# A change to a kernel

A Trainium2 kernel in Tile for eight cores. Each change is traced through the code before it is run; then its result is given, and at the end why.

## The inputs

From the reference program:

~~~python
D_MODEL = 1024
BATCH = 1
SEQ = 256
DEPTH = 2
HEAD_DIM = 64
MOBA_HEADS = 8
DSA_HEADS = 8
MOBA_BLOCK = 256
MOBA_TOPK = 3
MOBA_QCHUNK = 32
DSA_TOPK = 256
DSA_QBLOCK = 128
IDX_HEADS = 4
IDX_DIM = 64
REL_BUCKETS = 32
REL_MAX_DIST = 1024
MLA_HEADS = 16
MLA_Q_RANK = 384
MLA_KV_RANK = 256
MLA_NOPE = 64
MLA_ROPE = 32
MLA_V = 64
MLA_QK = MLA_NOPE + MLA_ROPE
MLA_QBLOCK = 128
ROPE_BASE = 10000.0
D_FF_DENSE = 2816
N_EXPERTS = 8
TOP_K = 2
D_FF_EXPERT = 3584
EPS = 1e-6
EVEN_IN_SIZES = [MOBA_HEADS * HEAD_DIM] * 3 + [DSA_HEADS * HEAD_DIM] * 3 + [IDX_HEADS * IDX_DIM, IDX_DIM, IDX_HEADS]
D_IN_EVEN = sum(EVEN_IN_SIZES)
ODD_IN_SIZES = [MLA_Q_RANK, MLA_KV_RANK, MLA_ROPE]
D_IN_ODD = sum(ODD_IN_SIZES)
kernel_name = "hybrid_moba_dsa_mla_moe"
_drawn_inputs = setup_float32
def setup_float32(seed: int = 0) -> dict:
    key = jax.random.key(0)
    ks = iter(jax.random.split(key, 40))
    f32 = jnp.float32
    def w(shape, fan_in):
        return jax.random.normal(next(ks), shape, f32) * (fan_in ** -0.5)
    def gain(shape):
        return 1.0 + 0.1 * jax.random.normal(next(ks), shape, f32)
    NE = (DEPTH + 1) // 2
    NO = DEPTH // 2
    return {
        "x": jax.random.normal(next(ks), (BATCH, SEQ, D_MODEL), f32),
        "rel_bias": 0.5 * jax.random.normal(next(ks), (REL_BUCKETS, MOBA_HEADS + DSA_HEADS), f32),
        "mix_norm_e": gain((NE, D_MODEL)),
        "w_in_e": w((NE, D_MODEL, D_IN_EVEN), D_MODEL),
        "moba_q_norm": gain((NE, HEAD_DIM)),
        "moba_k_norm": gain((NE, HEAD_DIM)),
        "dsa_q_norm": gain((NE, HEAD_DIM)),
        "dsa_k_norm": gain((NE, HEAD_DIM)),
        "w_out_e": w((NE, (MOBA_HEADS + DSA_HEADS) * HEAD_DIM, D_MODEL), (MOBA_HEADS + DSA_HEADS) * HEAD_DIM),
        "ffn_norm_e": gain((NE, D_MODEL)),
        "w_gate_e": w((NE, D_MODEL, D_FF_DENSE), D_MODEL),
        "w_up_e": w((NE, D_MODEL, D_FF_DENSE), D_MODEL),
        "w_down_e": w((NE, D_FF_DENSE, D_MODEL), D_FF_DENSE),
        "mix_norm_o": gain((NO, D_MODEL)),
        "w_in_o": w((NO, D_MODEL, D_IN_ODD), D_MODEL),
        "q_a_norm": gain((NO, MLA_Q_RANK)),
        "kv_a_norm": gain((NO, MLA_KV_RANK)),
        "w_uq": w((NO, MLA_Q_RANK, MLA_HEADS * MLA_QK), MLA_Q_RANK),
        "w_ukv": w((NO, MLA_KV_RANK, MLA_HEADS * (MLA_NOPE + MLA_V)), MLA_KV_RANK),
        "mla_q_norm": gain((NO, MLA_QK)),
        "mla_k_norm": gain((NO, MLA_QK)),
        "w_out_o": w((NO, MLA_HEADS * MLA_V, D_MODEL), MLA_HEADS * MLA_V),
        "ffn_norm_o": gain((NO, D_MODEL)),
        "w_router": w((NO, D_MODEL, N_EXPERTS), D_MODEL),
        "b_router": 0.01 * jax.random.normal(next(ks), (NO, N_EXPERTS), f32),
        "w_gate_o": w((NO, N_EXPERTS, D_MODEL, D_FF_EXPERT), D_MODEL),
        "w_up_o": w((NO, N_EXPERTS, D_MODEL, D_FF_EXPERT), D_MODEL),
        "w_down_o": w((NO, N_EXPERTS, D_FF_EXPERT, D_MODEL), D_FF_EXPERT),
    }
def setup_float32(seed=0):
    import zlib
    import numpy as np
    out = dict(_drawn_inputs(seed))
    spreads = {}
    factors = {}
    for name, (base, spread) in spreads.items():
        noise = np.random.default_rng([zlib.crc32(name.encode()), seed]).standard_normal(out[name].shape)
        drawn = base * np.exp(spread * noise) if base else spread * noise
        out[name] = __import__('jax').numpy.asarray(drawn.astype(out[name].dtype))
    for name, factor in factors.items():
        out[name] = (out[name] * factor).astype(out[name].dtype)
    return out
def setup_inputs():
    return {k: jnp.asarray(v).astype(jnp.bfloat16) for k, v in setup_float32(0).items()}
~~~

## The kernel

This version passes the check below. Parts that the changes do not touch are left out, as marked.

~~~python
import math
import ml_dtypes
import numpy as np
import concourse.bass as bass
import concourse.tile as tile
from concourse import mybir
BF = mybir.dt.bfloat16
F32 = mybir.dt.float32
AF = mybir.ActivationFunctionType
ALU = mybir.AluOpType
AX = mybir.AxisListType
EPS = 1e-6
NEG = -30000.0
GROUPS = [list(range(8))]
CORES = ("core_a", "core_b", "hbm")
def input_shard_spec():
    return {
        "w_gate_e": (None, None, CORES),
        "w_up_e": (None, None, CORES),
        "w_down_e": (None, CORES, None),
        "w_uq": (None, None, CORES),
        "w_ukv": (None, None, CORES),
        "w_gate_o": (None, CORES, None, None),
        "w_up_o": (None, CORES, None, None),
        "w_down_o": (None, CORES, None, None),
    }
def _bucket(d):
    n = np.maximum(d, 0)
    nf = np.maximum(n, 1).astype(np.float32)
    large = 16 + (np.log(nf / np.float32(16)) / np.float32(math.log(64)) * 16).astype(np.int32)
    return np.where(n < 16, n, np.minimum(large, 31))
def _consts():
    i = np.arange(128)
    ident = np.eye(128)
    anti = np.eye(128)[::-1]
    tri = (i[:, None] < i[None, :]).astype(float)
    ones = np.ones((128, 128))
    causal = np.where(i[None, :] > i[:, None], NEG, 0.0)
    bd = np.zeros((128, 128))
    bd[:64, :64] = 1 / 64
    bd[64:, 64:] = 1 / 64
    cb = np.concatenate([ident, anti, tri, ones, causal, bd], 1).astype(ml_dtypes.bfloat16)
    tok = (np.arange(2)[:, None, None] * 128 + np.arange(16)[None, :, None] + np.arange(8)[None, None, :] * 16).reshape(32, 8)
    ct = np.where(np.arange(256)[None, None, :] > tok[:, :, None], -1e30, 0.0).reshape(32, 2048).astype(ml_dtypes.bfloat16)
    iota1 = np.tile(np.arange(1, 257)[None], (128, 1))
    freqs = np.float32(10000.0) ** (-np.arange(16, dtype=np.float32) / 16)
    pos = np.arange(256, dtype=np.float32)
    ang = (pos[:, None] * freqs).astype(np.float32)
    c, s = np.cos(ang), np.sin(ang)
# ... lines 50 to 55 left out
    sel = np.tile(np.eye(32), (4, 1))
# ... lines 57 to 62 left out
def kernel(tc, ins, outs):
    nc = tc.nc
    V, S, G, T, SY = nc.vector, nc.scalar, nc.gpsimd, nc.tensor, nc.sync
# ... lines 66 to 71 left out
    u_dram = nc.dram_tensor("u_scratch", [2, 384], BF)
    with (
        tc.tile_pool(name="big", bufs=18) as big,
        tc.tile_pool(name="keep", bufs=1) as keep,
        tc.tile_pool(name="psum", bufs=8, space=bass.MemoryType.PSUM) as psp,
    ):
        wk0_cm = tc.tile_pool(name="wa", bufs=1)
# ... lines 79 to 83 left out
        def W(name):
            return big.tile([128, 4096], BF, tag="w", name=name)
        def P1(name, dt=F32):
            return psp.tile([128, 512 if dt == F32 else 1024], dt, tag="b", name=name)
        def mm(o, l, r, first, last):
            return T.matmul(o, l, r, start=first, stop=last)
        a1 = W("a1")
# ... lines 91 to 98 left out
        cb = keep.tile([128, 768], BF, name="cb")
        S.dma_start(out=cb[:], in_=cb_d[:])
        for t in range(2):
            SY.dma_start(out=x_sb[:, t, :], in_=x_src[t * 128:(t + 1) * 128, :])
        rb = wk0.tile([33, 2], BF, name="rb")
        rb_src = ins["rel_bias"].rearrange("b (g h) -> b g h", g=2)
        oh = wk0.tile([33, 384], BF, name="oh")
        V.memset(rb[:], 1.0)
        cf = keep.tile([128, 736], F32, name="cf")
        grow = wk0.tile([64, 128], BF, name="grow")
        V.memset(grow[:], 0.0)
        grow0 = wk0.tile([8, 128], BF, name="grow0")
        S.dma_start(out=grow0[:], in_=ins["mix_norm_e"][0].rearrange("(k p) -> k p", p=128))
        S.dma_start(out=oh[:], in_=oh_d[:])
        grow1 = wk0.tile([2, 128], BF, name="grow1")
        for i, (a, b) in enumerate((("moba_q_norm", "dsa_q_norm"), ("moba_k_norm", "dsa_k_norm"))):
            G.dma_start(out=grow1[i:i + 1, 0:64], in_=ins[a][0:1, :])
            G.dma_start(out=grow1[i:i + 1, 64:128], in_=ins[b][0:1, :])
        G.dma_start(out=cf[:], in_=cf_d[:])
        ident, anti, tri, ones, causal, bd64 = (cb[:, i * 128:(i + 1) * 128] for i in range(6))
        identf = cf[:, 0:128]
        iota1 = cf[:, 128:384]
        csT = cf[:, 384:640]
        dup = cf[:, 640:704]
        sel4 = cf[:, 704:736]
        wi_t = W("wi")
        wi = wi_t[:, 0:2592].rearrange("p (k c) -> p k c", k=8)
        w_in = ins["w_in_e"][0].rearrange("(k p) c -> p k c", p=128)
        for g in range(2):
            SY.dma_start(out=rb[0:32, g:g + 1], in_=rb_src[:, g, bass.ds(pid, 1)])
        SY.dma_start(out=wi, in_=w_in[:, :, 3072:3396])
# ... lines 130 to 138 left out
        ctab = wk0.tile([32, 256], BF, name="ctab")
        SY.dma_start(out=ctab[:], in_=ct_d[:, bass.ds(pid * 256, 256)])
# ... lines 141 to 146 left out
        xo = keep.tile([32, 1024], BF, name="xo", tag="sh2k")
        SY.dma_start(out=xo[:], in_=x_src[bass.ds(pid * 32, 32), :])
# ... lines 149 to 154 left out
        wr = keep.tile([128, 8, 8], BF, name="wr")
        G.dma_start(out=wr[:], in_=ins["w_router"][0].rearrange("(k p) e -> p k e", p=128))
        br = keep.tile([32, 8], BF, name="br")
        G.dma_start(out=br[:], in_=ins["b_router"][0:1, :].broadcast_to([32, 8]))
        def after(dma, name):
            tc.add_manual_dep(dma.ins, name, mybir.DependencyInfo(mybir.DependencyClass.Sync, mybir.DependencyReason.DATA), reason="weight window")
# ... lines 161 to 163 left out
        mg, mu, md = [], [], []
        chunks = [(l, n_, c) for c in range(7) for l, n_ in ((mg, "mg"), (mu, "mu"))] + [(md, "md", c) for c in range(8)]
        def load_chunks(n, gate=None):
            for i in range(n):
                lst, nm, c = chunks.pop(0)
                t = W(f"{nm}{c}")
                if nm == "md":
                    v = t[:, 0:3584].rearrange("p (q d) -> p q d", q=14)
                    src_ = wd_src[:, (c % 2) * 14:(c % 2) * 14 + 14, (c // 2) * 256:(c // 2) * 256 + 256]
                else:
                    v = t[:].rearrange("p (k f) -> p k f", k=8)
                    src_ = (wg_src if nm == "mg" else wu_src)[:, :, c * 512:(c + 1) * 512]
                dma = SY.dma_start(out=v, in_=src_)
                if gate is not None:
                    after(dma, gate.ins.name)
                lst.append(v)
        oT_all = keep.tile([128, 8, 32], BF, name="oT_all", tag="oTa")
        h1_all = keep.tile([128, 8, 256], BF, name="h1_all", tag="s4a")
        rs1 = keep.tile([128, 256], BF, name="rs1")
        c_all_t = keep.tile([128, 2048], BF, name="c_all", tag="s4b")
        c_all = c_all_t[:, 0:1536].rearrange("p (m t) -> p m t", m=6)
        hall = keep.tile([128, 2, 1024], BF, name="hall", tag="s4h")
        call = keep.tile([128, 2, 16], BF, name="call")
        zero = keep.tile([128, 128], BF, name="zero")
        G.memset(zero[:], 0.0)
        wk5 = keep.tile([128, 8, 128], BF, name="wk5")
        G.memset(wk5[:, :, 32:64], 0.0)
        wuqx = keep.tile([128, 3, 2, 128], BF, name="wuqx")
        gq96 = keep.tile([128, 1], F32, name="gq96")
        caus2 = keep.tile([128, 128], BF, name="caus2")
        xoT = keep.tile([128, 8, 32], F32, name="xoT", tag="rA")
        def exchange(o, i, kind, pattern, stream, **sizes):
            kw = {kind: pattern}
            if sizes:
                kw["sizes"] = sizes
            if kind == "reduce":
                kw["op"] = ALU.add
            tcx = tc.collective(
                replica_groups=GROUPS, shared_outs=[o], shared_ins=[i] if kind == "reduce" else [], sems=1, stream=stream)
            with tcx as cc:
                (recv,) = cc.sems
                inc = cc.remote_dma_broadcast_einops(o, i, remote_sem=recv, **kw)
                cc.wait_inc(recv, inc, acquire=[o], acquire_for_writing=[i] if kind == "reduce" else [])
        if True:
            wk = wk0
            zz = wk.tile([128, 256], BF, name="zz")
# ... lines 210 to 215 left out
            gT0 = wk.tile([128, 8], F32, name="gT0")
            V.tensor_copy(out=gT0[:], in_=pg0[:, 0:8])
            ssx = wk.tile([128, 2], F32, name="ssx")
            junk = a3[:, 0:1024]
            junk2 = a3[:, 1024:2048]
            epst = keep.tile([128, 1], F32, name="epst")
# ... lines 222 to 233 left out
            u_sb = wk.tile([2, 384], BF, name="u_sb")
            S.activation(u_sb[:], pu[0:2, 0:384], AF.Copy)
            SY.dma_start(out=u_dram[:], in_=u_sb[:])
            hank = wk.tile([128, 2, 256], BF, name="hank")
# ... lines 238 to 242 left out
            ho = wk.tile([128, 2, 8, 32], BF, name="ho")
# ... lines 244 to 246 left out
            lnx = wk.tile([128, 2], F32, name="lnx")
            rsx = wk.tile([128, 2], F32, name="rsx")
            S.activation(lnx[:], ssx[:], AF.Ln, bias=epst[:], scale=1.0 / 1024)
            S.activation(rsx[:], lnx[:], AF.Exp, scale=-0.5)
            dg = wk.tile([128, 2, 3, 128], BF, name="dg")
# ... lines 252 to 259 left out
            S.activation(rsrow, prs[0:64, 0:256], AF.Copy)
            pik = P1("pik")
            for hl, hT in ((0, hTh), (1, hTl)):
                for k in range(8):
                    mm(pik[0:64, 0:256], wi[:, k, 256:320], hT[:, k, :], hl == 0 and k == 0, hl == 1 and k == 7)
            piq = P1("piq")
            for h in range(4):
                for hl in range(2):
                    for k in range(8):
                        mm(piq[0:64, h * 32:(h + 1) * 32], wi[:, k, h * 64:(h + 1) * 64], ho[:, hl, k, :], hl == 0 and k == 0, hl == 1 and k == 7)
            piw = P1("piw")
            for h in range(4):
                for hl in range(2):
                    for k in range(8):
                        mm(piw[h * 32:(h + 1) * 32, 0:1], ho[:, hl, k, :], wi[:, k, 320 + h:321 + h], hl == 0 and k == 0, hl == 1 and k == 7)
            ikf = wi_t[0:64, 3584:4096].bitcast(F32)
            ikh = wk.tile([64, 256], BF, name="ikh")
            ikl = wk.tile([64, 256], BF, name="ikl")
            V.tensor_tensor(ikf, pik[0:64, 0:256], rsrow, ALU.mult)
            S.activation(ikh[:], ikf, AF.Copy)
            V.tensor_tensor(ikl[:], ikf, ikh[:], ALU.subtract)
            iqh = wk.tile([64, 128], BF, name="iqh")
            iql = wk.tile([64, 128], BF, name="iql")
            S.activation(iqh[:], piq[0:64, 0:128], AF.Copy)
            V.tensor_tensor(iql[:], piq[0:64, 0:128], iqh[:], ALU.subtract)
            iw = wk.tile([128, 1], F32, name="iw")
            V.tensor_copy(out=iw[:], in_=piw[:, 0:1])
            psx = P1("psx")
            mm(psx[:, 0:256], iqh[:], ikh[:], True, False)
            mm(psx[:, 0:256], iql[:], ikh[:], False, False)
            mm(psx[:, 0:256], iqh[:], ikl[:], False, True)
            rl = wk.tile([128, 256], F32, name="rl")
            V.tensor_scalar(rl[:], psx[:, 0:256], 0.0, iw[:], ALU.max, ALU.mult)
            psm = P1("psm")
            mm(psm[0:32, 0:256], sel4, rl[:], True, False)
            mm(psm[0:32, 0:256], ident[0:32, 0:32], ctab[:], False, True)
            sc = [wk.tile([32, 256], F32, name=f"sc{i}") for i in range(2)]
            m8 = wk.tile([32, 8], F32, name="m8")
# ... lines 298 to 302 left out
            mown = wk.tile([32, 256], BF, name="mown")
            mask_i = V.tensor_scalar(mown[:], src_, -2e38, NEG, ALU.is_ge, ALU.mult)
            tc.keep_in_program_order(mask_i)
            maskb = wk.tile([128, 2, 256], BF, name="maskb")
            exchange(maskb[:], mown[:], "repeat", "R (j u) f -> S (R u) j f", "xm", j=2)
            def load_rows(src, name, n):
                t = W(name)
                v = t[:, 0:n * src.shape[-1]].rearrange("p (k c) -> p k c", k=n)
                return t, v
# ... lines 312 to 340 left out
            gT1 = wk.tile([128, 2], F32, name="gT1")
            S.activation(gT1[:], pg1[:, 0:2], AF.Copy)
            gq8 = wk.tile([128, 1], F32, name="gq8")
            G.tensor_scalar(gq8[:], gT1[:, 0:1], 0.125, None, ALU.mult)
            vee = wk.tile([128, 2], F32, name="vee")
# ... lines 346 to 361 left out
            lnq = wk.tile([128, 512], F32, name="lnq")
# ... lines 363 to 375 left out
            v_sb = wk.tile([128, 2, 128], BF, name="v_sb")
# ... lines 377 to 380 left out
            gT = keep.tile([128, 64], F32, name="gT")
# ... lines 382 to 391 left out
            after(SY.dma_start(out=wo_v[0][:, 0:2], in_=src_o[:, 0:2, :]), mask_i.ins.name)
            def load_woo(g_i):
                after(SY.dma_start(out=wo_v[0][:, 2:4], in_=src_o[:, 2:4, :]), g_i.ins.name)
                after(SY.dma_start(out=wo_v[1], in_=src_o[:, 4:8, :]), g_i.ins.name)
            pl_dst = keep.tile([128, 256], BF, name="oTp", tag="oTsend")
            def attention(pool, heads, oTp, tag, rq=None):
                po = P1("po" + tag)
                segs = [[P1(f"pl{tag}{hi}{t}")[:, 0:128 * (t + 1)] for t in range(2)] for hi in range(2)]
                nmx = pool.tile([128, 2, 2], F32, name=f"nmx{tag}")
                sm = pool.tile([128, 2, 2], F32, name=f"sm{tag}")
                rc = pool.tile([128, 2, 2], F32, name=f"rc{tag}")
                pfs = [wuu_t[:, 1088 + hi * 768:1856 + hi * 768].bitcast(F32) if tag == "o" else a3[:, 2048 + hi * 768:2816 + hi * 768].bitcast(F32) for hi in range(2)]
                pbs = [pool.tile([128, 384], BF, name=f"pb{tag}{hi}") for hi in range(2)]
                for hi, (q, k, extra, vf) in enumerate(heads):
                    for t in range(2):
                        ex = extra(t)
                        mm(segs[hi][t], q[:, t * 128:(t + 1) * 128], k[:, 0:128 * (t + 1)], True, not ex)
                        for i, (l, r_, c0) in enumerate(ex):
                            mm(segs[hi][t][:, c0:], l, r_, False, i == len(ex) - 1)
                for t in range(2):
                    for hi in range(2):
                        V.tensor_reduce(nmx[:, hi, t:t + 1], segs[hi][t], AX.X, ALU.max, negate=True)
                        if rq is not None:
                            r1 = rq[:, hi * 2 + t:hi * 2 + t + 1]
                            V.tensor_tensor(nmx[:, hi, t:t + 1], nmx[:, hi, t:t + 1], r1, ALU.mult)
                        kw = {} if rq is None else {"scale": r1}
                        cs_ = slice(t * 128, t * 128 + 128 * (t + 1))
                        S.activation(pfs[hi][:, cs_], segs[hi][t], AF.Exp, bias=nmx[:, hi, t:t + 1], accum_out=sm[:, hi, t:t + 1], **kw)
                for t in range(2):
                    for hi in range(2):
                        cs_ = slice(t * 128, t * 128 + 128 * (t + 1))
                        V.reciprocal(rc[:, hi, t:t + 1], sm[:, hi, t:t + 1])
                        V.tensor_scalar(pbs[hi][:, cs_], pfs[hi][:, cs_], rc[:, hi, t:t + 1], None, ALU.mult)
                pts = []
                for hi in range(2):
                    ptp = P1(f"pt{tag}{hi}", BF)
                    for i in range(3):
                        T.transpose(ptp[:, i * 128:(i + 1) * 128], pbs[hi][:, i * 128:(i + 1) * 128], ident)
                    pts.append(ptp)
                for hi, (q, k, extra, vf) in enumerate(heads):
                    pt = pool.tile([128, 384], BF, name=f"ptb{tag}{hi}")
                    if hi == 0:
                        S.activation(pt[:], pts[hi][:, 0:384], AF.Copy)
                    else:
# ... lines 436 to 441 left out
                    if hi == 1:
                        if tag == "o":
                            load_chunks(2, i_)
                        else:
                            load_woo(i_)
            def ex_m(t):
                return [(anti, hank[:, 0, 128 - t * 128:256], 0)]
            def ex_d(t):
                return [(anti, hank[:, 1, 128 - t * 128:256], 0), (ident, maskb[:, t, 0:128 * (t + 1)], 0)]
            attention(wk, [
# ... lines 452 to 456 left out
        def out_proj(wk, o_all, wts, resT, name):
            pw = P1("pw" + name)
            for m in range(8):
                for k in range(8):
                    mm(pw[:, m * 32:(m + 1) * 32], wts[k][:, m * 128:(m + 1) * 128], o_all[:, k, :], k == 0, k == 7)
            xn = keep.tile([128, 8, 32], F32, name="xn" + name, tag="rB")
            V.tensor_tensor(xn[:], pw[:, 0:256].rearrange("p (k t) -> p k t", k=8), resT, ALU.add)
            return xn
        def rms_T(wk, xn, gname, name):
            sq = wk.tile([128, 8, 32], BF, name="sq" + name)
# ... lines 467 to 474 left out
            xg = wk.tile([128, 8, 32], F32, name="xg" + name)
            g0 = gcol[gname]
            V.tensor_tensor(xg[:], xn[:], gT[:, g0:g0 + 8].unsqueeze(2).broadcast_to([128, 8, 32]), ALU.mult)
            ve = wk.tile([128, 32], F32, name="ve" + name)
            rs = wk.tile([128, 32], F32, name="rs" + name)
# ... lines 480 to 482 left out
        with tc.tile_pool(name="wb", bufs=1) as wk:
# ... lines 484 to 491 left out
            h1 = wk.tile([128, 8, 32], BF, name="h1")
# ... lines 493 to 497 left out
            act = wk.tile([128, 3, 256], BF, name="act")
            for f in range(3):
# ... lines 500 to 504 left out
                sg = wk.tile([128, 256], F32, name=f"sg{f}")
# ... lines 506 to 511 left out
            ysb = wk.tile([128, 8, 8, 32], BF, name="ysb")
# ... lines 513 to 526 left out
            gd = wk.tile([128, 2, 32], BF, name="gd")
            S.activation(gd[:, 0, :], ysb[:, 7, 7, :], AF.Copy)
            i_ = V.tensor_copy(out=gd[:, 1, :], in_=gd[:, 0, :])
            load_chunks(2, i_)
            exchange(rs1[:], ysb[:].rearrange("p s m t -> p s (m t)"), "reduce", "R p S f -> S p f", "x2")
        with tc.tile_pool(name="wc", bufs=1) as wk:
            x2 = keep.tile([128, 8, 32], F32, name="x2", tag="rA")
            V.tensor_tensor(x2[:], x1[:], rs1[:].rearrange("p (k t) -> p k t", k=8), ALU.add)
            g0 = gcol["mix_norm_o"]
            h2 = wk.tile([128, 8, 32], BF, name="h2")
            V.tensor_tensor(h2[:], x2[:], gT[:, g0:g0 + 8].unsqueeze(2).broadcast_to([128, 8, 32]), ALU.mult)
            sq2 = wk.tile([128, 8, 32], BF, name="sq2")
            S.activation(sq2[:], x2[:], AF.Square)
# ... lines 540 to 547 left out
            ve2 = wk.tile([128, 32], F32, name="ve2")
            rs2_ = wk.tile([128, 32], F32, name="rs2_")
            S.activation(ve2[:], pss2[:, 0:32], AF.Ln, bias=epst[:], scale=1.0 / 1024)
            S.activation(rs2_[:], ve2[:], AF.Exp, scale=-0.5)
            vep = wk.tile([128, 32], F32, name="vep")
            V.tensor_scalar(vep[:], pss2[:, 0:32], EPS / 1024, EPS * EPS, ALU.mult, ALU.add)
            csq = wk.tile([128, 5, 32], BF, name="csq")
# ... lines 555 to 560 left out
            c_my = wk.tile([128, 6, 32], BF, name="c_my")
            V.memset(c_my[:, 5, :], 0.0)
            z5 = wk.tile([128, 32], F32, name="z5")
# ... lines 564 to 569 left out
            cg_ = wk.tile([128, 5, 32], F32, name="cg_")
            g0 = gcol["q_a_norm"]
            V.tensor_tensor(cg_[:], pcv[:, 0:5, :], gT[:, g0:g0 + 5].unsqueeze(2).broadcast_to([128, 5, 32]), ALU.mult)
            lnc = wk.tile([128, 2, 32], F32, name="lnc")
            rsc = wk.tile([128, 2, 32], F32, name="rsc")
# ... lines 575 to 594 left out
            sqk = wk.tile([64, 2, 256], BF, name="sqk_o")
            sqq = wk.tile([96, 512], BF, name="sqq_o")
            sqp = wk.tile([32, 256], BF, name="sqp_o")
            rk = wk.tile([128, 2, 256], F32, name="rk")
            kt = wk.tile([128, 2, 256], BF, name="kt")
# ... lines 600 to 605 left out
            zq = wk.tile([128, 2, 256], BF, name="zq")
# ... lines 607 to 618 left out
            rq = wk.tile([128, 4], F32, name="rq")
# ... lines 620 to 627 left out
            vb = wk.tile([128, 2, 128], BF, name="vb")
            S.activation(vb[:], pvv, AF.Copy)
            def ex_c(t):
                return [(ident, caus2[:], 128 * t)]
            oT2_all = keep.tile([128, 8, 32], BF, name="oT2_all", tag="oTa")
            oT2 = keep.tile([128, 256], BF, name="oT2", tag="oTsend")
# ... lines 634 to 637 left out
        wd_cm = tc.tile_pool(name="wd", bufs=1)
        wk = wd_cm.__enter__()
        if True:
            xe_t = wk.tile([128, 4096], BF, name="xe")
            G.memset(xe_t[:, 2048:4096], 0.0)
            sgs = [wk.tile([128, 256], F32, name=f"msg{i}") for i in range(2)]
# ... lines 644 to 648 left out
            sq3 = wk.tile([128, 8, 32], BF, name="sq3")
            S.activation(sq3[:], x3[:], AF.Square)
            xgh = wk.tile([128, 8, 32], BF, name="xgh")
            xgf = wk.tile([128, 8, 32], F32, name="xgf")
            xgl = wk.tile([128, 8, 32], BF, name="xgl")
# ... lines 654 to 666 left out
            hmy = wk.tile([32, 1024], BF, name="hmy")
            ln3 = wk.tile([32, 1], F32, name="ln3")
            rs3 = wk.tile([32, 1], F32, name="rs3")
            S.activation(ln3[:], pss3[0:32, 0:1], AF.Ln, bias=epst[0:32], scale=1.0 / 1024)
            S.activation(rs3[:], ln3[:], AF.Exp, scale=-0.5)
            lm = wk.tile([32, 16], F32, name="lm")
# ... lines 673 to 675 left out
            nm1 = wk.tile([32, 1], F32, name="nm1")
            V.tensor_scalar(nm1[:], mx8[:, 0:1], -1.0, None, ALU.mult)
            em = wk.tile([32, 16], F32, name="em")
            em_i = S.activation(em[:], lm[:], AF.Exp, bias=nm1[:])
            tc.keep_in_program_order(em_i)
            S.activation(hmy[:, 0:512], pht[0:32, 0:512], AF.Copy, scale=rs3[:])
            V.tensor_scalar(hmy[:, 512:1024], pht[0:32, 512:1024], rs3[:], None, ALU.mult)
            exchange(hall[:], hmy[:], "repeat", "R (j u) f -> S (R u) j f", "x5", j=2)
            e2 = wk.tile([32, 1], F32, name="e2")
            V.tensor_scalar(e2[:], em[:, 9:10], 1.0, None, ALU.add)
            V.reciprocal(e2[:], e2[:])
            sel = wk.tile([32, 8], F32, name="sel")
            V.scalar_tensor_tensor(sel[:], lg, mx8[:, 1:2], em[:, 0:8], ALU.is_ge, ALU.mult)
            cmy = wk.tile([32, 16], BF, name="cmy")
            V.tensor_scalar(cmy[:, 0:8], sel[:], e2[:], None, ALU.mult)
            i_ = V.scalar_tensor_tensor(cmy[:, 8:16], sel[:], e2[:], cmy[:, 0:8], ALU.mult, ALU.subtract)
            exchange(call[:], cmy[:], "repeat", "R (j u) f -> S (R u) j f", "x5b", j=2)
            load_chunks(len(chunks), i_)
            pz3 = P1("pz3")
            for i in range(13):
                mm(pz3[:, 0:256], ones, xgl[:].rearrange("p k t -> p (k t)"), True, True)
            pgus = [P1(f"mgu{i}") for i in range(3)]
            for pgu in pgus:
                mm(pgu[:], zero[:], cb[:, 0:512], True, True)
        if True:
            silu_i = S.preload_act_table(AF.Silu)
            after(silu_i, em_i.ins.name)
            tc.keep_in_program_order(silu_i)
            x3tm = keep.tile([128, 256], F32, name="x3tm", tag="rA")
            cg = wk.tile([128, 2], F32, name="cg")
            V.tensor_tensor(cg[:].unsqueeze(2), call[:, :, bass.ds(pid_v, 1)], call[:, :, bass.ds(pid_v + 8, 1)], ALU.add)
            mk = wk.tile([128, 2], BF, name="mk")
            V.tensor_scalar(mk[:], cg[:], 0.0, None, ALU.is_gt)
# ... lines 709 to 711 left out
            cnt = wk.tile([128, 1], mybir.dt.int32, name="cnt")
# ... lines 713 to 717 left out
            posm = wk.tile([128, 2], F32, name="posm")
            V.scalar_tensor_tensor(posm[:], pps[:, 0:2], 1.0, mk[:], ALU.add, ALU.mult)
            pm = wk.tile([128, 2, 256], BF, name="pm")
            pmg = wk.tile([128, 2, 256], BF, name="pmg")
            pgt = wk.tile([128, 2, 256], BF, name="pgt")
            xe = xe_t[:, 0:2048].rearrange("p (k s) -> p k s", k=8)
            yT = xe_t[:, 2048:4096].rearrange("p (m s) -> p m s", m=8)
            ac = wk.tile([128, 28, 256], BF, name="ac")
            ys = [wk.tile([128, 2, 256], BF, name=f"ys{i}") for i in range(2)]
            pieces = ((0, 2), (2, 1), (3, 1))
            part = [keep.tile([128, n_, 2, 256], BF, name=f"part{i}", tag=("s4a", "s4b", "hmy2")[i]) for i, (q0, n_) in enumerate(pieces)]
            for j in range(2):
                V.tensor_scalar(pm[:, j, :], iota1, posm[:, j:j + 1], None, ALU.is_equal)
            rs2 = keep.tile([128, 256], BF, name="rs2", tag="sh2k")
            fin = wk.tile([128, 256], BF, name="fin")
            fall = keep.tile([128, 2, 1024], BF, name="fall", tag="s4h")
            def reduce_in(i):
                q0, nq = pieces[i]
                r = slice(q0 * 32, (q0 + nq) * 32)
                exchange(rs2[r], part[i][:], "reduce", "R (S u) q j d -> S (q j u) d", f"x6{i}", j=2, q=nq)
            def send_out(i):
                q0, nq = pieces[i]
                r = slice(q0 * 32, (q0 + nq) * 32)
                c = slice(q0 * 256, (q0 + nq) * 256)
                V.tensor_tensor(fin[r], rs2[r], x3tm[r], ALU.add)
                for q in range(q0, q0 + nq):
                    exchange(fall[:, :, q * 256:(q + 1) * 256], fin[q * 32:(q + 1) * 32], "repeat", "R (u j) d -> S (R u) j d", f"x7{q}", j=2)
                (S if i == 1 else SY).dma_start(out=out[0][:, c].rearrange("(p j) d -> p j d", j=2), in_=fall[:, :, c])
            def gather(hs, dyn):
                for h in hs:
                    pxe = P1(f"pxe{h}")
                    pxev = pxe[:].rearrange("p (k s) -> p k s", k=2)
                    for k in range(2):
                        kk = h * 2 + k
                        for j in range(2):
                            mm(dyn(T, pxev[:, k, :]), hall[:, j, kk * 128:(kk + 1) * 128], dyn(T, pm[:, j, :]), j == 0, j == 1)
                    if h % 2 == 0:
                        S.activation(dyn(S, xe[:, h * 2:h * 2 + 2, :], 1), dyn(S, pxev, 1), AF.Copy)
                    else:
                        V.tensor_copy(out=dyn(V, xe[:, h * 2:h * 2 + 2, :], 1), in_=dyn(V, pxev, 1))
            ET = mybir.EngineType
            with tc.manual_schedule(engines={ET.PE, ET.Activation, ET.DVE}):
# ... lines 760 to 764 left out
                for e in (T, S, V):
                    r1, r4 = e.shape_register(0), e.shape_register(1)
                    e.move_shape([r1, r4], [[(1, nv)], [(1, nv), (256, 2)]])
                    regs[e] = (r1, r4)
                def dyn(e, ap, which=0):
                    return ap.shape_from_register(regs[e][which])
                gather((2, 3), dyn)
                for f in range(28):
# ... lines 773 to 778 left out
                    S.activation(dyn(S, sg[:]), dyn(S, pgu[:, 0:256]), AF.Silu)
                    V.tensor_tensor(ac[:, f, :], sg[:], pgu[:, 256:512], ALU.mult)
                    if f == 1:
                        for j in range(2):
                            V.tensor_scalar(pmg[:, j, :], iota1, posm[:, j:j + 1], cg[:, j:j + 1], ALU.is_equal, ALU.mult)
                    if f == 8:
                        p3 = P1("p3")
                        for k in range(8):
                            T.transpose(p3[(k // 2) * 32:(k // 2) * 32 + 32, (k % 2) * 128:(k % 2 + 1) * 128], x3[:, k, :], identf)
                        V.tensor_copy(out=x3tm[:], in_=p3[:, 0:256])
                    if f == 4:
                        ppt = P1("ppt", BF)
                        for c_ in range(2):
                            for j in range(2):
                                T.transpose(ppt[:, c_ * 256 + j * 128:c_ * 256 + (j + 1) * 128], pmg[:, j, c_ * 128:(c_ + 1) * 128], ident)
                        V.tensor_copy(out=pgt[:], in_=ppt[:, 0:512].rearrange("p (c t) -> p c t", c=2))
                pys = {}
                def down(q, m):
                    pys[q] = P1(f"mpy{q}{m}")
                    for f in range(28):
                        mm(dyn(T, pys[q][:, 0:256]), md[q * 2 + f // 14][:, f % 14, m * 128:(m + 1) * 128], dyn(T, ac[:, f, :]), f == 0, f == 27)
                    src_, dst_ = pys[q][:, 0:256], yT[:, q * 2 + m, :]
                    if m == 0:
                        S.activation(dyn(S, dst_), dyn(S, src_), AF.Copy)
                    else:
                        V.tensor_copy(out=dyn(V, dst_), in_=dyn(V, src_))
                def turn(q):
                    pt_ = P1(f"pyt{q}", BF)
                    for c_ in range(2):
                        for m in range(2):
                            T.transpose(pt_[:, c_ * 256 + m * 128:c_ * 256 + (m + 1) * 128], yT[:, q * 2 + m, c_ * 128:(c_ + 1) * 128], ident)
                    S.activation(ys[q % 2][:], pt_[:, 0:512].rearrange("p (c d) -> p c d", c=2), AF.Copy)
                def scatter(q):
                    pp = [P1(f"pp{q}{j}") for j in range(2)]
                    for j in range(2):
                        for c_ in range(2):
                            mm(pp[j][:, 0:256], pgt[:, c_, j * 128:(j + 1) * 128], ys[q % 2][:, c_, :], c_ == 0, c_ == 1)
                    pi = max(0, q - 1)
                    dst_ = part[pi][:, q - pieces[pi][0], :, :]
                    S.activation(dst_[:, 0, :], pp[0][:, 0:256], AF.Copy)
                    V.tensor_copy(out=dst_[:, 1, :], in_=pp[1][:, 0:256])
                for q in range(4):
                    down(q, 0)
                    if q:
                        turn(q - 1)
                    down(q, 1)
                    if q:
                        scatter(q - 1)
                    if q >= 2:
                        reduce_in(q - 2)
                turn(3)
                send_out(0)
                scatter(3)
                reduce_in(2)
                send_out(1)
                send_out(2)
        wd_cm.__exit__(None, None, None)
~~~

## The check

Each version is built for the chip and then run in the instruction-level simulator with its race detector on. The run must end, and the outputs must be finite and agree with the reference within bounds. A version can fail by a data race, a semaphore race, a deadlock, NaN or inf, wrong values, a read of memory that it has not written, or a refusal by the build. The simulator fills memory that was never written with NaN and refuses most reads of bytes that still belong to an earlier tile. Tile gives a tile its slot at its first write; tiles of one tag take their slots in the order in which the code first writes them, while other ready work may be reordered; a deadlock over slots is found when the kernel is built.

## Change 1, to the kernel above

~~~diff
--- before.py
+++ after.py
@@ -39,7 +39,8 @@
     bd = np.zeros((128, 128))
     bd[:64, :64] = 1 / 64
     bd[64:, 64:] = 1 / 64
-    cb = np.concatenate([ident, anti, tri, ones, causal, bd], 1).astype(ml_dtypes.bfloat16)
+    selu = np.tile(np.eye(16), (8, 1))
+    cb = np.concatenate([ident, anti, tri, ones, causal, bd, selu], 1).astype(ml_dtypes.bfloat16)
     tok = (np.arange(2)[:, None, None] * 128 + np.arange(16)[None, :, None] + np.arange(8)[None, None, :] * 16).reshape(32, 8)
     ct = np.where(np.arange(256)[None, None, :] > tok[:, :, None], -1e30, 0.0).reshape(32, 2048).astype(ml_dtypes.bfloat16)
     iota1 = np.tile(np.arange(1, 257)[None], (128, 1))
@@ -96,7 +97,7 @@
         V.memset(a2[:, 0:1], 0.0)
         V.memset(a3[:, 0:1], 0.0)
         x_src = ins["x"][0]
-        cb = keep.tile([128, 768], BF, name="cb")
+        cb = keep.tile([128, 784], BF, name="cb")
         S.dma_start(out=cb[:], in_=cb_d[:])
         for t in range(2):
             SY.dma_start(out=x_sb[:, t, :], in_=x_src[t * 128:(t + 1) * 128, :])
@@ -116,6 +117,7 @@
             G.dma_start(out=grow1[i:i + 1, 64:128], in_=ins[b][0:1, :])
         G.dma_start(out=cf[:], in_=cf_d[:])
         ident, anti, tri, ones, causal, bd64 = (cb[:, i * 128:(i + 1) * 128] for i in range(6))
+        selu = cb[:, 768:784]
         identf = cf[:, 0:128]
         iota1 = cf[:, 128:384]
         csT = cf[:, 384:640]
@@ -179,7 +181,6 @@
                 lst.append(v)
         oT_all = keep.tile([128, 8, 32], BF, name="oT_all", tag="oTa")
         h1_all = keep.tile([128, 8, 256], BF, name="h1_all", tag="s4a")
-        rs1 = keep.tile([128, 256], BF, name="rs1")
         c_all_t = keep.tile([128, 2048], BF, name="c_all", tag="s4b")
         c_all = c_all_t[:, 0:1536].rearrange("p (m t) -> p m t", m=6)
         hall = keep.tile([128, 2, 1024], BF, name="hall", tag="s4h")
@@ -263,10 +264,10 @@
                 for k in range(8):
                     mm(pik[0:64, 0:256], wi[:, k, 256:320], hT[:, k, :], hl == 0 and k == 0, hl == 1 and k == 7)
             piq = P1("piq")
+            piqv = piq[0:64, 0:256].rearrange("p (h a t) -> p h a t", h=4, a=2)
             for h in range(4):
-                for hl in range(2):
-                    for k in range(8):
-                        mm(piq[0:64, h * 32:(h + 1) * 32], wi[:, k, h * 64:(h + 1) * 64], ho[:, hl, k, :], hl == 0 and k == 0, hl == 1 and k == 7)
+                for k in range(8):
+                    mm(piqv[:, h], wi[:, k, h * 64:(h + 1) * 64], ho[:, :, k, :], k == 0, k == 7)
             piw = P1("piw")
             for h in range(4):
                 for hl in range(2):
@@ -275,19 +276,27 @@
             ikf = wi_t[0:64, 3584:4096].bitcast(F32)
             ikh = wk.tile([64, 256], BF, name="ikh")
             ikl = wk.tile([64, 256], BF, name="ikl")
+            V.tensor_tensor(ikh[:], pik[0:64, 0:256], rsrow, ALU.mult)
             V.tensor_tensor(ikf, pik[0:64, 0:256], rsrow, ALU.mult)
-            S.activation(ikh[:], ikf, AF.Copy)
             V.tensor_tensor(ikl[:], ikf, ikh[:], ALU.subtract)
+            iqa = wk.tile([64, 4, 32], F32, name="iqa")
+            S.activation(iqa[:], piqv[:, :, 0, :], AF.Copy)
+            iqf = wk.tile([64, 4, 32], F32, name="iqf")
             iqh = wk.tile([64, 128], BF, name="iqh")
             iql = wk.tile([64, 128], BF, name="iql")
-            S.activation(iqh[:], piq[0:64, 0:128], AF.Copy)
-            V.tensor_tensor(iql[:], piq[0:64, 0:128], iqh[:], ALU.subtract)
+            iqhv = iqh[:].rearrange("p (h t) -> p h t", h=4)
+            V.tensor_tensor(iqhv, piqv[:, :, 1, :], iqa[:], ALU.add)
+            V.tensor_tensor(iqf[:], piqv[:, :, 1, :], iqa[:], ALU.add)
+            V.tensor_tensor(iql[:].rearrange("p (h t) -> p h t", h=4), iqf[:], iqhv, ALU.subtract)
             iw = wk.tile([128, 1], F32, name="iw")
             V.tensor_copy(out=iw[:], in_=piw[:, 0:1])
             psx = P1("psx")
             mm(psx[:, 0:256], iqh[:], ikh[:], True, False)
             mm(psx[:, 0:256], iql[:], ikh[:], False, False)
             mm(psx[:, 0:256], iqh[:], ikl[:], False, True)
+            pzs = P1("pzs")
+            for i in range(4):
+                mm(pzs[:, 0:256], iqh[:], ikl[:], True, True)
             rl = wk.tile([128, 256], F32, name="rl")
             V.tensor_scalar(rl[:], psx[:, 0:256], 0.0, iw[:], ALU.max, ALU.mult)
             psm = P1("psm")
@@ -407,7 +416,9 @@
                         ex = extra(t)
                         mm(segs[hi][t], q[:, t * 128:(t + 1) * 128], k[:, 0:128 * (t + 1)], True, not ex)
                         for i, (l, r_, c0) in enumerate(ex):
-                            mm(segs[hi][t][:, c0:], l, r_, False, i == len(ex) - 1)
+                            e_i = mm(segs[hi][t][:, c0:], l, r_, False, i == len(ex) - 1)
+                        if tag == "e" and hi == 1:
+                            tc.keep_in_program_order(e_i)
                 for t in range(2):
                     for hi in range(2):
                         V.tensor_reduce(nmx[:, hi, t:t + 1], segs[hi][t], AX.X, ALU.max, negate=True)
@@ -426,7 +437,9 @@
                 for hi in range(2):
                     ptp = P1(f"pt{tag}{hi}", BF)
                     for i in range(3):
-                        T.transpose(ptp[:, i * 128:(i + 1) * 128], pbs[hi][:, i * 128:(i + 1) * 128], ident)
+                        t_i = T.transpose(ptp[:, i * 128:(i + 1) * 128], pbs[hi][:, i * 128:(i + 1) * 128], ident)
+                        if tag == "e":
+                            tc.keep_in_program_order(t_i)
                     pts.append(ptp)
                 for hi, (q, k, extra, vf) in enumerate(heads):
                     pt = pool.tile([128, 384], BF, name=f"ptb{tag}{hi}")
@@ -459,6 +472,10 @@
             for m in range(8):
                 for k in range(8):
                     mm(pw[:, m * 32:(m + 1) * 32], wts[k][:, m * 128:(m + 1) * 128], o_all[:, k, :], k == 0, k == 7)
+            if name == "1":
+                pz_ = P1("pz0")
+                for i in range(5):
+                    mm(pz_[:, 0:256], ones, o_all[:].rearrange("p k t -> p (k t)"), True, True)
             xn = keep.tile([128, 8, 32], F32, name="xn" + name, tag="rB")
             V.tensor_tensor(xn[:], pw[:, 0:256].rearrange("p (k t) -> p k t", k=8), resT, ALU.add)
             return xn
@@ -528,10 +545,17 @@
             S.activation(gd[:, 0, :], ysb[:, 7, 7, :], AF.Copy)
             i_ = V.tensor_copy(out=gd[:, 1, :], in_=gd[:, 0, :])
             load_chunks(2, i_)
-            exchange(rs1[:], ysb[:].rearrange("p s m t -> p s (m t)"), "reduce", "R p S f -> S p f", "x2")
+            xr = keep.tile([128, 8, 256], BF, name="xr", tag="s4h")
+            exchange(xr[:], ysb[:].rearrange("p s m t -> p s (m t)"), "rearrange", "R p S f -> S p R f", "x2")
+            pz_ = P1("pzy")
+            for i in range(13):
+                mm(pz_[:, 0:256], ones, ysb[:, 7].rearrange("p m t -> p (m t)"), True, True)
         with tc.tile_pool(name="wc", bufs=1) as wk:
             x2 = keep.tile([128, 8, 32], F32, name="x2", tag="rA")
-            V.tensor_tensor(x2[:], x1[:], rs1[:].rearrange("p (k t) -> p k t", k=8), ALU.add)
+            px2 = P1("px2")
+            for r in range(8):
+                mm(px2[:, 0:256], ident, xr[:, r, :], r == 0, r == 7)
+            V.tensor_tensor(x2[:], x1[:], px2[:, 0:256].rearrange("p (k t) -> p k t", k=8), ALU.add)
             g0 = gcol["mix_norm_o"]
             h2 = wk.tile([128, 8, 32], BF, name="h2")
             V.tensor_tensor(h2[:], x2[:], gT[:, g0:g0 + 8].unsqueeze(2).broadcast_to([128, 8, 32]), ALU.mult)
@@ -680,7 +704,7 @@
             tc.keep_in_program_order(em_i)
             S.activation(hmy[:, 0:512], pht[0:32, 0:512], AF.Copy, scale=rs3[:])
             V.tensor_scalar(hmy[:, 512:1024], pht[0:32, 512:1024], rs3[:], None, ALU.mult)
-            exchange(hall[:], hmy[:], "repeat", "R (j u) f -> S (R u) j f", "x5", j=2)
+            exchange(hall[:], hmy[:], "repeat", "R (u j) f -> S (R u) j f", "x5", j=2)
             e2 = wk.tile([32, 1], F32, name="e2")
             V.tensor_scalar(e2[:], em[:, 9:10], 1.0, None, ALU.add)
             V.reciprocal(e2[:], e2[:])
@@ -689,10 +713,18 @@
             cmy = wk.tile([32, 16], BF, name="cmy")
             V.tensor_scalar(cmy[:, 0:8], sel[:], e2[:], None, ALU.mult)
             i_ = V.scalar_tensor_tensor(cmy[:, 8:16], sel[:], e2[:], cmy[:, 0:8], ALU.mult, ALU.subtract)
-            exchange(call[:], cmy[:], "repeat", "R (j u) f -> S (R u) j f", "x5b", j=2)
+            exchange(call[:], cmy[:], "repeat", "R (u j) f -> S (R u) j f", "x5b", j=2)
             load_chunks(len(chunks), i_)
+            x3tm = keep.tile([16, 2, 1024], F32, name="x3tm")
+            x3v = x3[:].rearrange("p k (u j) -> p j k u", j=2)
+            for j in range(2):
+                for kk in range(2):
+                    p3 = P1(f"p3{j}{kk}")
+                    for k in range(4):
+                        T.transpose(p3[0:16, k * 128:(k + 1) * 128], x3v[:, j, kk * 4 + k, :], identf)
+                    S.activation(x3tm[:, j, kk * 512:(kk + 1) * 512], p3[0:16, :], AF.Copy)
             pz3 = P1("pz3")
-            for i in range(13):
+            for i in range(4):
                 mm(pz3[:, 0:256], ones, xgl[:].rearrange("p k t -> p (k t)"), True, True)
             pgus = [P1(f"mgu{i}") for i in range(3)]
             for pgu in pgus:
@@ -701,7 +733,6 @@
             silu_i = S.preload_act_table(AF.Silu)
             after(silu_i, em_i.ins.name)
             tc.keep_in_program_order(silu_i)
-            x3tm = keep.tile([128, 256], F32, name="x3tm", tag="rA")
             cg = wk.tile([128, 2], F32, name="cg")
             V.tensor_tensor(cg[:].unsqueeze(2), call[:, :, bass.ds(pid_v, 1)], call[:, :, bass.ds(pid_v + 8, 1)], ALU.add)
             mk = wk.tile([128, 2], BF, name="mk")
@@ -723,26 +754,29 @@
             xe = xe_t[:, 0:2048].rearrange("p (k s) -> p k s", k=8)
             yT = xe_t[:, 2048:4096].rearrange("p (m s) -> p m s", m=8)
             ac = wk.tile([128, 28, 256], BF, name="ac")
-            ys = [wk.tile([128, 2, 256], BF, name=f"ys{i}") for i in range(2)]
-            pieces = ((0, 2), (2, 1), (3, 1))
-            part = [keep.tile([128, n_, 2, 256], BF, name=f"part{i}", tag=("s4a", "s4b", "hmy2")[i]) for i, (q0, n_) in enumerate(pieces)]
+            ys = [wk.tile([128, 2, 128], BF, name=f"ys{i}") for i in range(2)]
+            pieces = ((0, 4), (4, 2), (6, 1), (7, 1))
+            part = [keep.tile([128, 2, n_ * 128], BF, name=f"part{i}", tag=("s4a", "s4b", "hmy2", "hmy3")[i]) for i, (u0, n_) in enumerate(pieces)]
             for j in range(2):
                 V.tensor_scalar(pm[:, j, :], iota1, posm[:, j:j + 1], None, ALU.is_equal)
-            rs2 = keep.tile([128, 256], BF, name="rs2", tag="sh2k")
-            fin = wk.tile([128, 256], BF, name="fin")
+            rcv = [wk.tile([128, 2, n_ * 128], BF, name=f"rcv{i}") for i, (u0, n_) in enumerate(pieces)]
+            fin = [wk.tile([16, 2, n_ * 128], BF, name=f"fin{i}") for i, (u0, n_) in enumerate(pieces)]
             fall = keep.tile([128, 2, 1024], BF, name="fall", tag="s4h")
             def reduce_in(i):
-                q0, nq = pieces[i]
-                r = slice(q0 * 32, (q0 + nq) * 32)
-                exchange(rs2[r], part[i][:], "reduce", "R (S u) q j d -> S (q j u) d", f"x6{i}", j=2, q=nq)
+                exchange(rcv[i][:].rearrange("p j d -> p (j d)"), part[i][:].rearrange("p j d -> p (j d)"),
+                         "rearrange", "R (S u) f -> S (R u) f", f"x6{i}", u=16)
             def send_out(i):
-                q0, nq = pieces[i]
-                r = slice(q0 * 32, (q0 + nq) * 32)
-                c = slice(q0 * 256, (q0 + nq) * 256)
-                V.tensor_tensor(fin[r], rs2[r], x3tm[r], ALU.add)
-                for q in range(q0, q0 + nq):
-                    exchange(fall[:, :, q * 256:(q + 1) * 256], fin[q * 32:(q + 1) * 32], "repeat", "R (u j) d -> S (R u) j d", f"x7{q}", j=2)
-                (S if i == 1 else SY).dma_start(out=out[0][:, c].rearrange("(p j) d -> p j d", j=2), in_=fall[:, :, c])
+                u0, n_ = pieces[i]
+                c = slice(u0 * 128, (u0 + n_) * 128)
+                nj = 2 if n_ > 2 else 1
+                for a in range(nj):
+                    js = slice(a, a + 1) if nj == 2 else slice(0, 2)
+                    pr = P1(f"pr{i}{a}")
+                    prv = pr[0:16, 0:n_ * 256 // nj].rearrange("p (j d) -> p j d", d=n_ * 128)
+                    mm(prv, selu, rcv[i][:, js, :], True, True)
+                    V.tensor_tensor(fin[i][:, js, :], prv, x3tm[:, js, c], ALU.add)
+                exchange(fall[:, :, c], fin[i][:], "repeat", "R u j d -> S (R u) j d", f"x7{i}")
+                (S if i == 2 else SY).dma_start(out=out[0][:, c].rearrange("(p j) d -> p j d", j=2), in_=fall[:, :, c])
             def gather(hs, dyn):
                 for h in hs:
                     pxe = P1(f"pxe{h}")
@@ -781,55 +815,44 @@
                     if f == 1:
                         for j in range(2):
                             V.tensor_scalar(pmg[:, j, :], iota1, posm[:, j:j + 1], cg[:, j:j + 1], ALU.is_equal, ALU.mult)
-                    if f == 8:
-                        p3 = P1("p3")
-                        for k in range(8):
-                            T.transpose(p3[(k // 2) * 32:(k // 2) * 32 + 32, (k % 2) * 128:(k % 2 + 1) * 128], x3[:, k, :], identf)
-                        V.tensor_copy(out=x3tm[:], in_=p3[:, 0:256])
                     if f == 4:
                         ppt = P1("ppt", BF)
                         for c_ in range(2):
                             for j in range(2):
                                 T.transpose(ppt[:, c_ * 256 + j * 128:c_ * 256 + (j + 1) * 128], pmg[:, j, c_ * 128:(c_ + 1) * 128], ident)
                         V.tensor_copy(out=pgt[:], in_=ppt[:, 0:512].rearrange("p (c t) -> p c t", c=2))
-                pys = {}
-                def down(q, m):
-                    pys[q] = P1(f"mpy{q}{m}")
+                def down(u):
+                    py = P1(f"mpy{u}")
                     for f in range(28):
-                        mm(dyn(T, pys[q][:, 0:256]), md[q * 2 + f // 14][:, f % 14, m * 128:(m + 1) * 128], dyn(T, ac[:, f, :]), f == 0, f == 27)
-                    src_, dst_ = pys[q][:, 0:256], yT[:, q * 2 + m, :]
-                    if m == 0:
-                        S.activation(dyn(S, dst_), dyn(S, src_), AF.Copy)
-                    else:
-                        V.tensor_copy(out=dyn(V, dst_), in_=dyn(V, src_))
-                def turn(q):
-                    pt_ = P1(f"pyt{q}", BF)
+                        mm(dyn(T, py[:, 0:256]), md[(u // 2) * 2 + f // 14][:, f % 14, (u % 2) * 128:(u % 2) * 128 + 128], dyn(T, ac[:, f, :]), f == 0, f == 27)
+                    V.tensor_copy(out=dyn(V, yT[:, u, :]), in_=dyn(V, py[:, 0:256]))
+                def turn(u):
+                    pt_ = P1(f"pyt{u}", BF)
                     for c_ in range(2):
-                        for m in range(2):
-                            T.transpose(pt_[:, c_ * 256 + m * 128:c_ * 256 + (m + 1) * 128], yT[:, q * 2 + m, c_ * 128:(c_ + 1) * 128], ident)
-                    S.activation(ys[q % 2][:], pt_[:, 0:512].rearrange("p (c d) -> p c d", c=2), AF.Copy)
-                def scatter(q):
-                    pp = [P1(f"pp{q}{j}") for j in range(2)]
+                        T.transpose(pt_[:, c_ * 128:(c_ + 1) * 128], yT[:, u, c_ * 128:(c_ + 1) * 128], ident)
+                    S.activation(ys[u % 2][:], pt_[:, 0:256].rearrange("p (c d) -> p c d", c=2), AF.Copy)
+                def scatter(u):
+                    pp = P1(f"pp{u}")
                     for j in range(2):
                         for c_ in range(2):
-                            mm(pp[j][:, 0:256], pgt[:, c_, j * 128:(j + 1) * 128], ys[q % 2][:, c_, :], c_ == 0, c_ == 1)
-                    pi = max(0, q - 1)
-                    dst_ = part[pi][:, q - pieces[pi][0], :, :]
-                    S.activation(dst_[:, 0, :], pp[0][:, 0:256], AF.Copy)
-                    V.tensor_copy(out=dst_[:, 1, :], in_=pp[1][:, 0:256])
-                for q in range(4):
-                    down(q, 0)
-                    if q:
-                        turn(q - 1)
-                    down(q, 1)
-                    if q:
-                        scatter(q - 1)
-                    if q >= 2:
-                        reduce_in(q - 2)
-                turn(3)
-                send_out(0)
-                scatter(3)
-                reduce_in(2)
+                            mm(pp[:, j * 128:(j + 1) * 128], pgt[:, c_, j * 128:(j + 1) * 128], ys[u % 2][:, c_, :], c_ == 0, c_ == 1)
+                    pi = [i for i, (u0, n_) in enumerate(pieces) if u0 <= u][-1]
+                    d0 = (u - pieces[pi][0]) * 128
+                    S.activation(part[pi][:, :, d0:d0 + 128], pp[:, 0:256].rearrange("p (j d) -> p j d", j=2), AF.Copy)
+                    if u + 1 == sum(pieces[pi]):
+                        reduce_in(pi)
+                for u in range(8):
+                    down(u)
+                    if u:
+                        turn(u - 1)
+                    if u > 1:
+                        scatter(u - 2)
+                    if u == 7:
+                        send_out(0)
+                scatter(6)
+                turn(7)
                 send_out(1)
+                scatter(7)
                 send_out(2)
+                send_out(3)
         wd_cm.__exit__(None, None, None)
~~~

### Trace

1. The diff, hunk by hunk.
 - `selu`: `cb` grows from 768 to 784 columns.
 - `rs1` is removed.
 - `piq`: 64 columns per head instead of 32. `ikh`, `iqh` and `iql` are derived differently, with new tiles `iqa` and `iqf`.
 - `pzs`, `pz0` and `pzy`: PSUM tiles written by matmuls and never read.
 - Program-order pins on attention "e".
 - `x2`: becomes "rearrange" into `xr` (tag `s4h`) and is summed in `px2`.
 - `x5` and `x5b`: token split `(j u)` becomes `(u j)`.
 - `x3tm`: becomes [16,2,1024] F32, filled before the experts.
 - Tail: units u=0..7, pieces (0,4),(4,2),(6,1),(7,1), tiles `rcv`, `fin` and `pr`, tag `hmy3`.

2. `piq`: does one head's start flag damage another's sum? `piqv[:, h]` is [64,2,32], and `ho[:, :, k, :]` is [128,2,32]. Head 0 runs k=0..7 on columns 0-63 and is complete before head 1 starts on 64-127; head 3 ends at column 255. The Trainium skill's PSUM page says that a first matmul clears the bank's written bits, not its data. No group is open across a start, so the sums survive.

3. Are the high and low halves combined correctly? `iqa` copies a=0, and `iqhv` and `iqf` each add a=1, so `iql = iqf - iqh` is the rounding remainder of the same sum. Each add has one PSUM input and one SBUF input, as VectorE requires. `ikh` is rounded from the same product that `ikf` holds, and `ikf` is written before `ikl` reads it. This closes.

4. Dummy matmuls: `pzs` reads `iqh` and `ikl`, written above it. `pz0` reads `o_all`, just used by `pw`. `pzy` reads `ysb[:, 7]`, whose shape [128,8,32] flattens to 256 columns. Does the exchange overwrite `ysb` under that read? `ysb` is the exchange's input, which it only reads. Each dummy fits one bank and holds its slot only until its own last write.

5. Pins: is `e_i` always bound where it is pinned? Both `ex_m` and `ex_d` return non-empty lists, so the inner loop binds it. The pinned score matmuls precede the pinned transposes in code, and the data flows the same way. Part of attention is left out, but the printed order makes no cycle.

6. `x2`: `"R p S f -> S p R f"` maps [128,8,256] to [128,8,256]. `px2` adds `ident` times `xr[:, r]` for r=0..7, start at 0 and stop at 7, which is the former sum over cores. Does tag `s4h` (one slot) order its tiles? First writes run `xr` at x2, `hall` at x5, `fall` at x70. `xr` is last read by `px2`, before `hall` is needed, and `hall` is last read by the gathers, before `fall`. `exchange` declares the destination in `shared_outs`, covering peer writes. The sizes are 4096 bytes each.

7. Token order: `x5` now puts token R*32+2u+j at partition R*16+u, index j. `call` uses the same split, so `pm` and `pmg` stay aligned with `hall`. The output `(p j)` gives 2p+j, with p=R*16+u: the same token. `x3v` uses `(u j)` too. It is consistent throughout.

8. `x3tm`: for j=0, kk=0, four transposes of [128,16] fill p3[0:16, 0:512], and the copy fills features 0-511. The last trip, j=1, kk=1, fills 512-1023. All 2048 values per partition are written before the first `send_out`. Each `p3` is 2 KiB, one bank. Identity and data are both F32.

9. Tail schedule. u=0: `down(0)`. u=1: `down(1)`, `turn(0)`. u=2: `turn(1)`, `scatter(0)`. u=5: `scatter(3)`, where 3+1 = 0+4 triggers `reduce_in(0)`. u=7: `scatter(5)` triggers `reduce_in(1)`, then `send_out(0)`. Afterwards `scatter(6)` and `scatter(7)` trigger 2 and 3. Each `send_out(i)` follows `reduce_in(i)` on every core in one order, so no core waits for a send placed behind its own wait.

10. Is `ys` overwritten early? `turn(u-1)` writes the slot opposite to the one `scatter(u-2)` reads. `turn(7)` writes slot 1, last read by `scatter(5)`. `pp` takes two sequential groups in disjoint columns of one bank, which is safe as in step 2.

11. Reduction: `"R (S u) f -> S (R u) f"` with u=16 gives rows R*16+u, and `selu` repeats eye(16) eight times, so row u sums the eight cores. Piece 0 uses two matmuls of 512 columns, piece 1 one of 2*256=512, pieces 2 and 3 256 each: never above one bank. The add has one PSUM input and starts at partition 0. `x7` repeats [16,2,d] to [128,2,d] over exactly the columns `c`, and the four slices cover 0-1023.

12. Space: growth is `x3tm` 8192, `rcv` 4096, `fin` 4096-512, `cb` 32, `hmy3` 512, less `rs1` 512, `ys` 1024 and `hmy2` 512. That is 14368 bytes before padding and small phase-local tiles. The printed tiles live in the expert phase sum to about 225,000 bytes, with `big` at 147,456. That is under the 229,376 active bytes but above the roughly 212,992 that the Trainium skill's SBUF page gives after descriptor scratch. The reserve in force and the left-out tiles are not visible, so the total cannot be settled; this stays the open risk.

13. Weighing: indexing, ordering, bank use and first writes all close on printed lines. The riskiest new access is `rcv` through `selu`, closed by the `(R u)` pattern matching the tiled identity. The forecast is a pass, with a space refusal by the build as the main alternative.

Verdict before the run: it passes the check (chance of passing: 60 in 100).

### Result

The version was refused by the build.

~~~text
ValueError: Not enough space for pool "wd" with 40.9375 kb per partition, max_allocated=0 in MemoryType.SB. There was 28.90625 kb per partition left
Pool allocated at kernel.py:732
~~~

## Trying a fix

Step 12 found it. Pool `wd` needs 40.9375 kb (41,920 bytes) and 28.90625 kb (29,600) is left: short by 12,320. `x3tm` must reuse `s4a` and `s4b`, `part` the slots `sh2k`, `rA` and `oTa`, and `fin` the dead bytes of `ac`.

~~~diff
--- before.py
+++ after.py
@@ -716,5 +716,5 @@
             exchange(call[:], cmy[:], "repeat", "R (u j) f -> S (R u) j f", "x5b", j=2)
             load_chunks(len(chunks), i_)
-            x3tm = keep.tile([16, 2, 1024], F32, name="x3tm")
+            x3tm = [keep.tile([16, 2, 512], F32, name=f"x3tm{i}", tag=("s4a", "s4b")[i]) for i in range(2)]
             x3v = x3[:].rearrange("p k (u j) -> p j k u", j=2)
             for j in range(2):
@@ -723,5 +723,5 @@
                     for k in range(4):
                         T.transpose(p3[0:16, k * 128:(k + 1) * 128], x3v[:, j, kk * 4 + k, :], identf)
-                    S.activation(x3tm[:, j, kk * 512:(kk + 1) * 512], p3[0:16, :], AF.Copy)
+                    S.activation(x3tm[kk][:, j, :], p3[0:16, :], AF.Copy)
             pz3 = P1("pz3")
             for i in range(4):
@@ -754,12 +754,13 @@
             xe = xe_t[:, 0:2048].rearrange("p (k s) -> p k s", k=8)
             yT = xe_t[:, 2048:4096].rearrange("p (m s) -> p m s", m=8)
-            ac = wk.tile([128, 28, 256], BF, name="ac")
+            ac_t = wk.tile([128, 7168], BF, name="ac")
+            ac = ac_t[:].rearrange("p (f s) -> p f s", f=28)
             ys = [wk.tile([128, 2, 128], BF, name=f"ys{i}") for i in range(2)]
             pieces = ((0, 4), (4, 2), (6, 1), (7, 1))
-            part = [keep.tile([128, 2, n_ * 128], BF, name=f"part{i}", tag=("s4a", "s4b", "hmy2", "hmy3")[i]) for i, (u0, n_) in enumerate(pieces)]
+            part = [keep.tile([128, 2, n_ * 128], BF, name=f"part{i}", tag=("sh2k", "rA", "oTa", "hmy3")[i]) for i, (u0, n_) in enumerate(pieces)]
             for j in range(2):
                 V.tensor_scalar(pm[:, j, :], iota1, posm[:, j:j + 1], None, ALU.is_equal)
             rcv = [wk.tile([128, 2, n_ * 128], BF, name=f"rcv{i}") for i, (u0, n_) in enumerate(pieces)]
-            fin = [wk.tile([16, 2, n_ * 128], BF, name=f"fin{i}") for i, (u0, n_) in enumerate(pieces)]
+            fin = [ac_t[0:16, u0 * 256:(u0 + n_) * 256].rearrange("p (j d) -> p j d", j=2) for u0, n_ in pieces]
             fall = keep.tile([128, 2, 1024], BF, name="fall", tag="s4h")
             def reduce_in(i):
@@ -775,6 +776,7 @@
                     prv = pr[0:16, 0:n_ * 256 // nj].rearrange("p (j d) -> p j d", d=n_ * 128)
                     mm(prv, selu, rcv[i][:, js, :], True, True)
-                    V.tensor_tensor(fin[i][:, js, :], prv, x3tm[:, js, c], ALU.add)
-                exchange(fall[:, :, c], fin[i][:], "repeat", "R u j d -> S (R u) j d", f"x7{i}")
+                    h0 = (u0 % 4) * 128
+                    V.tensor_tensor(fin[i][:, js, :], prv, x3tm[u0 // 4][:, js, h0:h0 + n_ * 128], ALU.add)
+                exchange(fall[:, :, c], fin[i], "repeat", "R u j d -> S (R u) j d", f"x7{i}")
                 (S if i == 2 else SY).dma_start(out=out[0][:, c].rearrange("(p j) d -> p j d", j=2), in_=fall[:, :, c])
             def gather(hs, dyn):
~~~

`keep` gives back 8,192 bytes for `x3tm` and 512 for `hmy2`; `wd` falls by 4,096 to 37,824, against 38,304 left. The reused slots' printed earlier tiles are read before the new writes, and every `fin` write follows `down(7)`, the last read of `ac`. Risks are a left-out late reader of a reused slot, the chain of views, and a second fault that the refusal hid. Chance of passing: 72 in 100.

The patched version passed the check.

The run confirms that the space, reused slots and views of `ac_t` pass together; no hunk was tested alone, and the patched version was not run on a chip. The patch cures the shortage and keeps the change's scheme. No printed overlap is given up: every `pr` matmul already follows `down(7)`. "`x3tm` must reuse `s4a` and `s4b`" is too strong, since any dead space of 8,192 bytes would do.

## Why change 1 failed

The deciding rule is that a pool's whole reservation has to fit in what the other live pools leave, and that a tile of 16 partitions still reserves its bytes on all 128. The message gives both sizes. The change grew the live tiles by about 14,368 bytes; set against the shortfall, that puts the room before it at about 2,048 bytes, if tag `hmy2` had no larger tile.

On a chip. The build refuses this version, so no program exists and nothing reaches a chip.

The trace in hindsight. Step 12 went wrong in its conclusion, not its count. It found about 225,000 bytes in use, above the 212,992 that remain after descriptor scratch on the Trainium skill's SBUF page, then wrote "the total cannot be settled" because the reserve and left-out tiles were not visible. Left-out live tiles can only add to the sum, and the reserve was stated on the page that it cited.

The printed tiles add up to 147,456 for `big`, about 35,704 for `keep` and 41,472 for `wd` before its small tiles: 224,632, over by about 11,800. The message bears out the limit: `big` and `keep` as printed plus the 29,600 left give 212,760, about 208 KiB. Step 13 then ranked an overrun already computed below a pass. The deciding steps 6, 7, 9 and 11, on slot order, token order, the tail schedule and the reduction, hold; the patched version keeps that scheme and passed.

To carry over. When a change adds tiles, including ones of few partitions, add up the live pools against the usable SBUF per partition (208 KiB on trn2 after the descriptor scratch). If the printed tiles of the pools open together exceed it, with each tag counted once per slot, forecast a build refusal, since unseen live tiles only add.
